# A change to a kernel

A Trainium2 kernel in raw Bass. Each change is traced through the code before it is run; then its result is given, and at the end why.

## The inputs

From the reference program:

~~~python
D_MODEL = 1024
BATCH = 1
SEQ = 256
DEPTH = 2
PLE_DIM = 256
SC_WIDTH = 512
SC_CONV = 3
GLA_HEADS = 4
GLA_DK = 64
GLA_DV = 128
GLA_GATE_RANK = 16
GLA_TAU = 16.0
GLA_CHUNK = 64
MLA_HEADS = 4
MLA_NOPE = 128
MLA_ROPE = 64
MLA_V = 128
MLA_Q_RANK = 256
MLA_KV_RANK = 128
ROPE_THETA = 10000.0
Q_BLOCK = 128
N_GROUPS = 8
EXPERTS_PER_GROUP = 8
N_EXPERTS = N_GROUPS * EXPERTS_PER_GROUP
TOP_K = 2
EXPERT_HIDDEN = 256
MOE_BLOCK = 128
DN_ALPHA = (2 * DEPTH) ** 0.25
DN_BETA = (8 * DEPTH) ** -0.25
LN_EPS = 1e-5
RMS_EPS = 1e-6
GLA_QK = GLA_HEADS * GLA_DK
GLA_VW = GLA_HEADS * GLA_DV
MLA_QK = MLA_NOPE + MLA_ROPE
MLA_VW = MLA_HEADS * MLA_V
IN_SPLIT_SIZES = (SC_WIDTH, SC_WIDTH, SC_WIDTH,
                  GLA_QK, GLA_QK, GLA_VW, GLA_GATE_RANK, GLA_VW,
                  MLA_Q_RANK, MLA_KV_RANK, MLA_ROPE,
                  D_MODEL, D_MODEL, D_MODEL)
BR_WIDTH = SC_WIDTH + GLA_VW + MLA_VW
kernel_name = "hybrid_conv_gla_mla_hmoe_deepnorm"
~~~

The reference program's inputs, by name, type and shape:

~~~text
x: float32 [1, 256, 1024]
p: float32 [2, 1, 256, 256]
positions: int32 [1, 256]
ln0_g: float32 [1024]
ln0_b: float32 [1024]
w_in: float32 [2, 1024, 6608]
w_conv: float32 [2, 3, 512]
w_gla_gate: float32 [2, 16, 256]
b_gla_gate: float32 [2, 256]
gla_norm_g: float32 [2, 128]
mla_q_norm_g: float32 [2, 256]
mla_kv_norm_g: float32 [2, 128]
w_uq: float32 [2, 256, 768]
w_ukv: float32 [2, 128, 1024]
w_br: float32 [2, 1536, 1024]
w_o: float32 [2, 1024, 1024]
ln1_g: float32 [2, 1024]
ln1_b: float32 [2, 1024]
w_grp: float32 [2, 1024, 8]
b_grp: float32 [2, 8]
w_exp: float32 [2, 1024, 8, 8]
b_exp: float32 [2, 8, 8]
w_gate: float32 [2, 64, 1024, 256]
w_up: float32 [2, 64, 1024, 256]
w_down: float32 [2, 64, 256, 1024]
ln2_g: float32 [2, 1024]
ln2_b: float32 [2, 1024]
w_ple_gate: float32 [2, 1024, 1024]
b_ple_gate: float32 [2, 1024]
w_ple_up: float32 [2, 256, 1024]
ln3_g: float32 [2, 1024]
ln3_b: float32 [2, 1024]
~~~

## The kernel

This version passes the check below. Parts that the changes do not touch are left out, as marked.

~~~python
from contextlib import ExitStack
import numpy as np
import concourse.bass as bass
from concourse import mybir
F32 = mybir.dt.float32
I32 = mybir.dt.int32
U32 = mybir.dt.uint32
ALU = mybir.AluOpType
ACT = mybir.ActivationFunctionType
AX = mybir.AxisListType
D, SEQ, DEPTH, PLE = 1024, 256, 2, 256
T, K = SEQ // 128, D // 128
SC, GH, DK, DV, LR, CH = 512, 4, 64, 128, 16, 64
TAU = 16.0
MH, NOPE, ROPE, MV, QR, KVR = 4, 128, 64, 128, 256, 128
# ... lines 16 to 22 left out
C_V = C_QK + 2 * GH * DK
C_LR = C_V + GH * DV
C_R = C_LR + LR
C_LAT = C_R + GH * DV
# ... lines 27 to 34 left out
JOBS = ["xT0_lo", "xT0_hi", "xT1_lo", "xT1_hi", "lat", "grP", "gqk", "vecT", "glr", "z", "latT", "krT", "gvQ",
        "gvR", "qn", "qr", "kn", "vv", "ktT", "ab", "qrT", "AT", "sc0", "kv0", "kv2", "sc1", "cxP", "cxQ", "pT0", "pT1",
        "glao", "uT", "yc", "none", "none"]
# ... lines 38 to 67 left out
    runs, n = [], 0
# ... lines 69 to 89 left out
        runs = [split_runs(gate[i] + up[i] + down[i]) for i in range(2)]
# ... lines 91 to 119 left out
PLAN = plan()
# ... lines 121 to 123 left out
PAIRS = (MID - 2) // 2
def build(nc, a):
    ctx = ExitStack()
    with ctx:
        def sb(name, shape, dt=F32):
            return ctx.enter_context(nc.sbuf_tensor(name, shape, dt))
        def sem(name):
            return ctx.enter_context(nc.semaphore(name))
        ring = sb("ring", [128, RING, SLOT])
        x = sb("x", [128, T, D])
        xT = sb("xT", [128, K, SEQ])
        ident = sb("ident", [128, 128])
        gmask = sb("gmask", [128, 128], I32)
        smask = sb("smask", [128, 128])
        tri = sb("tri", [128, 128])
        ones = sb("ones", [128, 128])
        iota = sb("iota", [128, NE])
        iota32m = sb("iota32m", [128, 7])
        cos = sb("cos", [128, T, ROPE // 2])
        sin = sb("sin", [128, T, ROPE // 2])
        pads = sb("pads", [128, 2560])
        qpad = pads[:, 0:1024].rearrange("p (h n) -> p h n", h=GH)
        ATm = pads[:, 1024:2048].rearrange("p (t h n) -> p t h n", t=T, h=GH)
        krp = pads[:, 2048:2560].rearrange("p (t i n) -> p t i n", t=T, i=2)
        mats = sb("mats", [128, 1288])
        wlr = mats[:, 0:128].rearrange("p (k n) -> p k n", k=K)
        gnorm = mats[:, 128:256]
        wr = mats[:, 256:832].rearrange("p (k n) -> p k n", k=K)
        br = mats[:, 832:904]
        wgg = mats[:, 1032:1288]
        vec = mats[0:65, 904:1032]
        vecT = sb("vecT", [128, 65])
        lnT = sb("lnT", [128, 16])
        st = sb("st", [128, 64])
        minus_half = sb("minus_half", [128, 8])
        st6 = sb("st6", [128, T, 2, 6])
        mv = sb("mv", [128, T, 2])
        rstd = sb("rstd", [128, T])
        NS = 19592
        S = sb("scratch", [128, NS])
        used = [0]
        def area(n):
            o = used[0]
            used[0] += n
            assert used[0] <= NS, used[0]
# ... lines 169 to 187 left out
        ke = v2(oM + 3584, 2, SEQ)
# ... lines 189 to 193 left out
        vg = v2(area(1024), T, 512)
        rs = v2(area(1024), T, GH, DV)
        oSt = area(1536)
        St = v2(oSt, 3, 2, 256)
# ... lines 198 to 201 left out
        pT0 = v2(oL, MH, SEQ)
        pT1 = v2(oL + 1024, MH, 128)
        vm = v2(area(1024), T, 512)
        oKr = area(512)
        krT = v2(oKr, 2, SEQ)
        qrT = v2(area(512), 2, SEQ)
        oS = area(1536)
        sc0 = v2(oS, MH, 128)
        sc1 = v2(oS + 512, MH, SEQ)
        qr = v2(oS, T, MH, ROPE)
        rope_tmp = [v2(oS + 512 + 256 * i, T, MH, ROPE // 2) for i in range(4)]
# ... lines 213 to 220 left out
        qnT = v2(oQ, MH, SEQ)
        ycT = v2(oQ, MH, SEQ)
        oK = area(1024)
        knT = v2(oK, MH, SEQ)
        ybT = v2(oK, GH, SEQ)
# ... lines 226 to 246 left out
        x1T = [xT[:, :, 0:128], pads[:, 0:1024].rearrange("p (k n) -> p k n", k=K)]
# ... lines 248 to 259 left out
        xgT = pads[:, 0:1024].rearrange("p (k n) -> p k n", k=K)
        ysb = mats[:, 0:1024]
        silu = pads[:, 1024:1280]
        hperm = pads[:, 1280:1536].rearrange("p (c n) -> p c n", c=2)
        hT = pads[:, 1536:1792].rearrange("p (c n) -> p c n", c=2)
        PwT = pads[:, 1792:2048]
        Psel = [pads[:, 2048 + 256 * i:2304 + 256 * i].rearrange("p (t n) -> p t n", t=T) for i in range(2)]
        lg = pads[:, 1024:1168].rearrange("p (t n) -> p t n", t=T)
        rt = pads[:, 1168:1296].rearrange("p (t n) -> p t n", t=T)
        asg = pads[:, 1296:1424].rearrange("p (t n) -> p t n", t=T)
        alpha_ident = pads[:, 1424:1552]
        big = [pads[:, 1024 * i:1024 * i + 1024].rearrange("p (a b) -> p a b", a=OVER) for i in range(2)]
# ... lines 272 to 277 left out
        ps = ctx.enter_context(nc.psum_tensor("ps", [128, 8, 512], F32))
# ... lines 279 to 317 left out
        ht_full, ht_ready = sem("ht_full"), sem("ht_ready")
        y_low, y_full, y_ready, y_high = sem("y_low_full"), sem("y_full"), sem("y_ready"), sem("y_high")
        combined, last_parts = sem("combined"), sem("last_down_third_quarter")
        last_quarter, low_combined = sem("last_down_quarter"), sem("low_combined")
        out_done = sem("out_done")
        last_half, out_half = sem("last_half"), sem("out_half")
        last_low = sem("last_product_low")
        passed = sem("waits_passed")
        power_in, power_out = sem("power_in"), sem("power_out")
        eps_added, mixed = sem("eps_added"), sem("mixed")
        first_rank, second_logits, first_P = sem("first_rank"), sem("second_logits"), sem("first_P")
        gathered_low = sem("gathered_low")
        weights_ready = sem("weights_ready")
        def bank(p, i=0):
            return 2 * (p % 4) + i
        def job(name):
            n = JOBS.index(name)
            return n % 4, len([j for j in JOBS[n % 4:n:4] if j != "none"])
        def pair(name):
            p = job(name)[0]
# ... lines 338 to 343 stand in the diff
        def wait_free(eng, name, L):
            p, i = job(name)
            eng.wait_ge(free[p], L * JOBS_OF[p] + (i + 1))
        def wait_read(eng, name, L):
            p, i = job(name)
            eng.wait_ge(free[p], L * JOBS_OF[p] + (i + 2))
        def unit_pos(name):
            return UNITS.index(name) if name in UNITS else TAIL0 + TAIL.index(name)
        def slot_ap(i):
            if i < RING:
                return ring[:, i, :]
            if i == XSLOT:
                return x.rearrange("p t d -> p (t d)")
            o = slot0 + SLOT * (i - RING)
            return S[:, o:o + SLOT]
        def run_ap(slots):
            step = slots[1] - slots[0] if len(slots) > 1 else 1
            if slots[0] < RING:
                return ring[:, slots[0]:slots[-1] + 1:step, :]
            if slots[0] == XSLOT:
                return slot_ap(XSLOT).unsqueeze(1)
# ... lines 365 to 401 left out
        def _(sp):
            def issue(q, L, src, dst):
                wait_slot(q, L)
                sp.dma_start(dst, src).then_inc(landed[PLAN[L]["slots"][q]], 16)
# ... lines 406 to 425 left out
            def rows_unit(q, L, w, r0, nk, c0, nc_):
                dst = slot_ap(PLAN[L]["slots"][q])[:, 0:nk * nc_].rearrange("p (k n) -> p k n", k=nk)
                issue(q, L, w_rows(w, L, r0, nk, c0, nc_), dst)
            def small_loads(L):
# ... lines 430 to 436 left out
                sp.dma_start(gnorm[:, :], a["gla_norm_g"][L:L + 1, :].to_broadcast([128, DV])).then_inc(small, 16)
# ... lines 438 to 443 left out
                sp.dma_start(br[:, 0:NG], a["b_grp"][L:L + 1, :].to_broadcast([128, NG])).then_inc(small, 16)
                sp.dma_start(br[:, NG:NLG], a["b_exp"][L:L + 1, :].to_broadcast([128, NE])).then_inc(small, 16)
# ... lines 446 to 450 left out
            for L in range(DEPTH):
                for q, name in enumerate(UNITS):
                    if q == 4:
                        if L == 0:
                            sp.dma_start(slot_ap(PLAN[0]["carried"]), a["ln0"].rearrange("g d -> (g d)").unsqueeze(0)
                                         .to_broadcast([128, 2 * D])).then_inc(landed[PLAN[0]["carried"]], 16)
# ... lines 457 to 461 left out
                    elif name == "uq":
                        rows_unit(q, L, a["w_uq"], 0, 2, 0, MH * (NOPE + ROPE))
                    elif name == "ukv":
                        rows_unit(q, L, a["w_ukv"], 0, 1, 0, MH * (NOPE + MV))
# ... lines 466 to 472 left out
                    elif name == "ln1":
                        issue(q, L, a["ln1"][L:L + 1, :, :].rearrange("l g d -> l (g d)")
                              .to_broadcast([128, 2 * D]), slot_ap(PLAN[L]["slots"][q]))
                def load(s, n, count, experts, arrived, step=None, skipped=0):
# ... lines 477 to 483 left out
                    src = w[bass.ds(experts[n % 4], count), :, :]
                    src = src.rearrange("e (p k) n -> p e (k n)", k=K if n < 8 else 2)
                    sp.dma_start(run_ap(PLAN[L]["slots"][q:q + count]), src).then_inc(arrived[leader_of(L, s, n)], 16)
# ... lines 487 to 534 left out
                for c, o, size in ((0, 0, D), (1, 0, 512), (1, 512, 512)):
                    for n in range(4):
# ... lines 537 to 539 left out
                        src = a["w_down"][e:e + 1, :, :].rearrange("e (p c) n -> p c (e n)", c=2)
                        sp.dma_start(slot_ap(slot)[:, D * c + o:D * c + o + size], src[:, c, o:o + size]).then_inc(
                            landed[leader_of(L, ALLG - 1, 8 + n)] if c == 0 else (last_quarter if o else last_parts), 16)
                for i, name in enumerate(TAIL):
                    q = TAIL0 + i
                    if name in ("ln2", "ln3"):
                        issue(q, L, a[name][L:L + 1, :, :].rearrange("l g d -> l (g d)")
                              .to_broadcast([128, 2 * D]), slot_ap(PLAN[L]["slots"][q]))
# ... lines 548 to 553 left out
                    elif name == "bple":
                        issue(q, L, a["b_ple_gate"][L:L + 1, :].to_broadcast([128, D]),
# ... lines 556 to 563 left out
        def _(pool):
# ... lines 565 to 572 left out
            pool.memset(ident[:, :], 0.0).then_inc(pool_chain, 1)
            pool.wait_ge(pool_chain, 1)
            pool.affine_select(out=ident[:, :], in_=ident[:, :], compare_op=ALU.not_equal, fill=1.0, base=0,
# ... lines 576 to 581 left out
            pool.memset(smask[:, :], 0.0)
# ... lines 583 to 594 left out
            c(pool.memset(pads[:, :], 0.0))
            pool.affine_select(out=gmask_f[:, :], in_=gmask_f[:, :], compare_op=ALU.is_ge, fill=0.0, base=0,
                               pattern=[[1, 128]], channel_multiplier=-1)
            pool.affine_select(out=smask[:, :], in_=smask[:, :], compare_op=ALU.is_ge, fill=-1e30, base=0,
# ... lines 599 to 606 left out
            for L in range(DEPTH):
# ... lines 608 to 611 left out
                for i in range(3):
                    for t in range(T):
                        rsqrt_of_norm(L, f"ln{i + 1}", t, 6 * L + 2 * i + t + 3)
                    if i == 1 and L + 1 < DEPTH:
                        for t in range(T):
                            wait_full(pool, f"acc{t}", L)
                        pool.memset(pads[:, :], 0.0).then_inc(pads_zero, 1)
        @block.tensor
        def _(pe):
            mm = pe.matmul
            def start_job(name, L):
                wait_free(pe, name, L)
            def end_job(name, ins):
                ins.then_inc(full[job(name)[0]], 1)
            def fm(name, units, L, nk=K, rhs=None, release=True):
# ... lines 627 to 632 left out
                for m in range(4):
                    for k in range(nk):
                        ins = mm(out[:, m * SEQ:m * SEQ + SEQ], w[k // per][:, k % per, m * 128:m * 128 + 128],
# ... lines 636 to 641 left out
            def tm_tile(name, units, L, ncols, t):
# ... lines 643 to 645 left out
                for k in range(K):
# ... lines 647 to 649 left out
                    ins = mm(half(name, t)[:, 0:ncols], xT[:, k, 128 * t:128 * t + 128], w[k // 4][:, k % 4, :],
# ... lines 651 to 666 left out
            def product(out, lhsT, rhs, more=False, signal=None):
                last = lhsT.shape[1] - 1
                for k in range(last + 1):
                    ins = mm(out, lhsT[:, k, :], rhs[:, k, :], start=(k == 0 and not more), stop=(k == last),
                             skip_group_check=True)
# ... lines 672 to 680 left out
            def keep_clock(out, n):
                for _ in range(n):
                    mm(out, ident[:, :], ident[:, :].unsqueeze(1).to_broadcast([128, out.shape[1], 128]), start=True, stop=True)
            def transposes_of_x(prefix, rnd, L, t):
                for n, part in enumerate(("lo", "hi")):
# ... lines 686 to 689 left out
                    for kk in range(4):
                        k = 4 * n + kk
                        ins = pe.transpose(half(name, 0)[:, kk * 128:kk * 128 + 128],
                                           x[:, t, k * 128:k * 128 + 128], ident[:, :])
# ... lines 694 to 699 left out
            def tm_quarter(name, unit_names, lhsT, L, t, n, between=None):
                start_job(name, L)
                for k in range(K):
# ... lines 703 to 706 left out
                    ins = mm(half(name, 0), lhsT[:, k, 128 * t:128 * t + 128], w[:, k % 4, :],
# ... lines 708 to 714 left out
            keep_clock(ps[:, 7, :].rearrange("p (a n) -> p a n", a=4), IDLE["first LayerNorm"])
            pe.wait_ge(pre_vec, 16)
            pe.transpose(ps[:, 6, 0:16], ln0rows, ident[0:16, 0:16]).then_inc(ln0_full, 1)
            keep_clock(ps[:, 7, :].rearrange("p (a n) -> p a n", a=4), IDLE["first x"])
            transposes_of_x("xT", 0, 0, 0)
            pe.wait_ge(lnT_ready, 1)
            keep_clock(ps[:, 7, :].rearrange("p (a n) -> p a n", a=4), IDLE["first xT"])
            for L in range(DEPTH):
# ... lines 723 to 740 left out
                end_job("vecT", pe.transpose(pair("vecT")[:, 0:65], vec[:, :], ident[0:65, 0:65]))
                start_job("glr", L)
                wl = wlr.rearrange("p k n -> p (k n)")
                for k in range(K):
                    j, n = k % 4, (LR if k == K - 1 else 32)
                    ins = mm(pair("glr")[32 * j:32 * j + n, 0:SEQ], wl[:, LR * k:LR * k + n], xT[:, k, :],
# ... lines 747 to 751 left out
                start_job("krT", L)
                for i in range(2):
                    for t in range(T):
                        o = i * SEQ + t * 128
                        ins = pe.transpose(pair("krT")[:, o:o + 128], krp[:, t, i, :], ident[:, :])
                end_job("krT", ins)
                wait_read(pe, "glr", L)
                start_job("z", L)
                for i in range(2):
                    ins = mm(pair("z")[:, i * SEQ:i * SEQ + SEQ], wgg[:, i * 128:i * 128 + 128], glrT,
# ... lines 762 to 766 left out
                for i in range(3):
                    for t in range(T):
                        o = i * SEQ + t * 128
                        ins = pe.transpose(pair("latT")[:, o:o + 128], lat[:, t, i * 128:i * 128 + 128], ident[:, :])
# ... lines 771 to 787 left out
                wuq = unit("uq", L)[:, 0:2 * MH * (NOPE + ROPE)].rearrange("p (k h n) -> p k h n", k=2, h=MH)
                first = True
                for h in range(MH):
                    for k in range(2):
                        ins = mm(pair("qn")[:, h * SEQ:h * SEQ + SEQ], wuq[:, k, h, 0:NOPE], cqT[:, k, :],
# ... lines 793 to 798 left out
                for t in range(T):
                    for k in range(2):
                        ins = mm(half("qr", t)[:, 0:MH * ROPE], cqT[:, k, 128 * t:128 * t + 128],
# ... lines 802 to 804 left out
                wukv = unit("ukv", L)[:, 0:MH * (NOPE + MV)].rearrange("p (h n) -> p h n", h=MH)
                start_job("kn", L)
                for h in range(MH):
                    ins = mm(pair("kn")[:, h * SEQ:h * SEQ + SEQ], wukv[:, h, 0:NOPE], ckvT, start=True, stop=True)
                end_job("kn", ins)
                start_job("vv", L)
                for t in range(T):
                    ins = mm(half("vv", t), ckvT[:, 128 * t:128 * t + 128], wukv[:, :, NOPE:NOPE + MV],
# ... lines 813 to 815 left out
                once(pe, "ktF_ready", L)
                start_job("ktT", L)
                for t in range(T):
                    for i in range(2):
                        o = (t * 2 + i) * 128
                        ins = pe.transpose(pair("ktT")[:, o:o + 128], ktF[:, i, 128 * t:128 * t + 128], ident[:, :])
                        if t == 0 and i == 0:
                            flush(ins)
                once(pe, "router_sums_ready", L)
                end_job("ktT", mm(half("ktT", 1)[:, 0:2 * NLG], ones[:, :], router_sums, start=True, stop=True))
                fm("ab", ("ab0", "ab1"), L, rhs=xT)
                once(pe, "qr_ready", L)
                start_job("qrT", L)
                for i in range(2):
                    for t in range(T):
                        o = i * SEQ + t * 128
                        ins = pe.transpose(pair("qrT")[:, o:o + 128],
                                           qr[:, t, 2 * i:2 * i + 2, :].rearrange("p h n -> p (h n)"), ident[:, :])
                        if i == 0 and t == 0:
                            flush(ins)
# ... lines 836 to 855 stand in the diff
                scores("sc0", 0, 128)
                wait_read(pe, "ktT", L)
                once(pe, "vg_ready", L)
                def increments(name, chunks):
                    start_job(name, L)
                    for c in chunks:
                        p0, t = 64 * (c % 2), c // 2
                        for i in range(2):
                            ins = mm(half(name, c % 2)[:, i * 256:i * 256 + 256], kt[p0:p0 + 64, t, i, :],
                                     vg[p0:p0 + 64, t, i * 256:i * 256 + 256], start=True, stop=True)
                    end_job(name, ins)
                increments("kv0", (0, 1))
                increments("kv2", (2,))
                scores("sc1", 1, SEQ)
                c0, c1 = quarters("ac", L)
                x0, x1 = quarters("ax", L)
                wait_unit(pe, "ac0", L)
                start_job("cxP", L)
                product(half("cxP", 0), x11, c0, False, cx_full)
                once(pe, "xs_cx_ready", L)
                once(pe, "ws_cx_ready", L)
                start_job("cxQ", L)
                product(half("cxQ", 0), xs_cx[0], blocks(t1_cx), False, cx_full)
                product(half("cxQ", 1), xs_cx[2], x0, False, cx_full)
                wait_unit(pe, "ac1", L)
                pe.wait_ge(cx_read, 3 * L + 1)
                product(half("cxP", 0), x12, c1, True, cx_full)
                once(pe, "t2_cx_ready", L)
                end_job("cxP", product(half("cxP", 1), xs_cx[1], c0))
                pe.wait_ge(cx_read, 3 * L + 2)
                product(half("cxQ", 0), xs_cx[3], x1, True, cx_full)
                once(pe, "t4_cx_ready", L)
                pe_release(1)
                pe.wait_ge(cx_read, 3 * L + 3)
                end_job("cxQ", product(half("cxQ", 1), x22, c1, True))
                pe_release(3)
                once(pe, "soft0_ready", L)
# ... lines 893 to 921 stand in the diff
                for i in range(4):
                    for t in range(T):
                        o = i * SEQ + t * 128
                        ins = pe.transpose(pair("uT")[:, o:o + 128], cx[:, t, 128 * i:128 * i + 128], ident[:, :])
                end_job("uT", ins)
                wait_read(pe, "pT0", L)
                wait_read(pe, "pT1", L)
                wait_read(pe, "vv", L)
                start_job("yc", L)
                for h in range(MH):
                    o = h * SEQ
                    ins = mm(pair("yc")[:, o:o + SEQ], vm[:, 0, h * 128:h * 128 + 128], pT0[:, h, :],
                             start=True, stop=True, skip_group_check=True)
                    if h == 0:
                        flush(ins)
                    ins = mm(pair("yc")[:, o + 128:o + 256], vm[:, 1, h * 128:h * 128 + 128], pT1[:, h, :],
                             start=False, stop=True, skip_group_check=True)
                end_job("yc", ins)
                def yb_transposes():
                    wait_read(pe, "glao", L)
                    start_job("ybT", L)
                    for h in range(GH):
                        for t in range(T):
                            o = h * SEQ + t * 128
                            ins = pe.transpose(pair("ybT")[:, o:o + 128], rs[:, t, h, :], ident[:, :])
# ... lines 947 to 1013 left out
                def merged_transposes(t, n):
# ... lines 1015 to 1017 left out
                    for kk in range(4):
                        k = 4 * n + kk
                        ins = pe.transpose(half(name, 0)[:, kk * 128:kk * 128 + 128],
                                           merged[:, t, k * 128:k * 128 + 128], ident[:, :])
# ... lines 1022 to 1040 left out
                def mixed_transposes(t, n):
# ... lines 1042 to 1044 left out
                    for kk in range(4):
                        k = 4 * n + kk
                        ins = pe.transpose(half(name, 0)[:, kk * 128:kk * 128 + 128],
                                           x[:, t, k * 128:k * 128 + 128], ident[:, :])
# ... lines 1049 to 1051 left out
                def logits(t, n):
# ... lines 1053 to 1056 left out
                    for k in range(4 * n, 4 * n + 4):
                        ins = mm(out[:, 0:NLG], x1T[t][:, k, :], wr[:, k, :], start=(k == 0), stop=(k == K - 1))
# ... lines 1059 to 1064 left out
                def rank_of_first_tile():
# ... lines 1066 to 1068 left out
                    mm(r[:, 0:NE], tri[:, :], asg[:, 0, :], start=True, stop=True, skip_group_check=True)
                    mm(r[:, NE:3 * NE], ones[:, :], asg[:, 0, :].unsqueeze(1).to_broadcast([128, 2, NE]),
                       start=False, stop=False, skip_group_check=True).then_inc(first_rank, 1)
# ... lines 1072 to 1080 left out
                def begin_acc(t):
# ... lines 1082 to 1084 left out
                    for n in range(2):
# ... lines 1086 to 1092 left out
                        ins = mm(half(f"acc{t}", n), alpha_ident, x[:, t, 512 * n:512 * n + 512],
                                 start=True, stop=True, skip_group_check=True)
# ... lines 1095 to 1102 left out
                def gather_of_first_tile():
# ... lines 1104 to 1106 left out
                    for k in range(K):
                        mm(ps[:, k // 4, (k % 4) * 128:(k % 4) * 128 + 128], xT[:, k, 0:128], Psel[0][:, 0, :],
                           start=(k % 4 == 0), stop=False, skip_group_check=True)
                def gather_of_second_tile(c):
                    pe.wait_ge(P_ready, c)
                    once(pe, "xp_ready", L)
                    for k in range(K):
                        if k == 4:
                            once(pe, "xp_high_ready", L)
                        ins = mm(ps[:, k // 4, (k % 4) * 128:(k % 4) * 128 + 128], xT[:, k, 128:256], Psel[0][:, 1, :],
                                 start=False, stop=True, skip_group_check=True)
# ... lines 1118 to 1121 left out
                keep_clock(ps[:, 7, :].rearrange("p (a n) -> p a n", a=4), IDLE["router"])
                once(pe, "asg_ready", L)
                r = half("rank", 0)
                mm(r[:, NE:2 * NE], tri[:, :], asg[:, 1, :], start=False, stop=True, skip_group_check=True)
                end_job("rank", mm(r[:, 2 * NE:3 * NE], ones[:, :], asg[:, 1, :], start=False, stop=True,
                                   skip_group_check=True))
# ... lines 1128 to 1137 left out
                def gather(c, pb):
                    pe.wait_ge(P_ready, c)
                    for k in range(K):
                        for t in range(T):
                            ins = mm(ps[:, k // 4, (k % 4) * 128:(k % 4) * 128 + 128], xT[:, k, 128 * t:128 * t + 128],
# ... lines 1143 to 1149 left out
                def gate_up(s, arrived, count, step=0, first=False, between=None, taken=None):
                    for i in range(2):
                        w = [slot_of(s, 4 * i + j, arrived, count, step).rearrange("p (k n) -> p k n", k=K)
                             for j in range(4)]
                        for k in range(K):
                            if taken is not None and i == 0 and k % 4 == 0:
                                pe.wait_ge(xg_a if k == 0 else xg_d, taken)
                            for j in range(4):
                                ins = mm(ps[32 * j:32 * j + 32, 2, i * 256:i * 256 + 256],
# ... lines 1159 to 1169 left out
                def hidden_transposes(c):
                    pe.wait_ge(h_ready, c)
                    for cc in range(2):
                        ins = pe.transpose(ps[:, 3, 128 * cc:128 * cc + 128], hperm[:, cc, :], ident[:, :])
                        if cc == 0:
                            ins.then_inc(ring_free, 1)
                    ins.then_inc(ht_full, 1)
                def weight_transposes(c, pb):
                    pe.wait_ge(ht_ready, c)
                    pe.wait_ge(weights_ready, c)
                    for t in range(T):
                        ins = pe.transpose(ps[:, 3, 256 + 128 * t:384 + 128 * t], Pw[pb][:, t, :], ident[:, :])
                    ins.then_inc(pwt_full, 1)
                def down(s, arrived, count, step=0, parted=False):
                    if parted:
                        slots = [PLAN[L]["slots"][q] for q in LAST_DOWN]
                        w = [slot_ap(slot).rearrange("p (c n) -> p c n", c=2) for slot in slots]
                        order = [(n, cc) for cc in range(2) for n in range(2)]
                    else:
                        w = [slot_of(s, 8 + j, arrived, count, step).rearrange("p (c n) -> p c n", c=2) for j in range(4)]
                        order = [(n, cc) for n in range(2) for cc in range(2)]
                    for n, cc in order:
                        if parted and (n, cc) == (0, 0):
# ... lines 1193 to 1195 left out
                        elif parted and cc == 1:
                            pe.wait_ge((last_parts, last_quarter)[n], 64 * (L + 1))
                        for j in range(4):
                            ins = mm(ps[32 * j:32 * j + 32, n, :], hT[:, cc, 32 * j:32 * j + 32],
                                     w[j][:, cc, n * 512:n * 512 + 512], start=(cc == 0), stop=(cc == 1),
                                     skip_group_check=parted)
                            if n == 1 and cc == 1 and j == 2:
                                ins.then_inc(ring_free, 3)
                        if cc == 1:
                            ins.then_inc((y_low, y_full)[n], 1)
                def combination(t, n):
                    return mm(half(f"acc{t}", n), PwT[:, 128 * t:128 * t + 128], ysb[:, n * 512:n * 512 + 512],
                              start=False, stop=True, skip_group_check=True)
# ... lines 1209 to 1228 left out
                def p_transposes():
# ... lines 1230 to 1232 left out
                    for i in range(2):
                        for t in range(T):
                            o = i * SEQ + t * 128
                            ins = pe.transpose(pair("pTr")[:, o:o + 128], pin[:, t, i * 128:i * 128 + 128], ident[:, :])
                    end_job("pTr", ins)
                def section(s0, ends):
# ... lines 1239 to 1263 left out
                    idle = ps[:, 0, 0:128].rearrange("p (a n) -> p a n", a=1)
# ... lines 1265 to 1294 left out
                def ple_up(n, t):
# ... lines 1296 to 1298 left out
                    for k in range(2):
                        ins = mm(half(f"pu{n}", t), pT[:, k, 128 * t:128 * t + 128],
# ... lines 1301 to 1320 left out
                def last_quarter_in_eighths():
                    start_job("pg11", L)
                    w = [unit(un, L).rearrange("p (k n) -> p k n", k=4) for un in pgw[2:4]]
                    for c in (slice(0, 256), slice(256, 512)):
                        for k in range(K):
                            ins = mm(half("pg11", c.start // 256)[:, c], xT[:, k, 128:256], w[k // 4][:, k % 4, c],
                                     start=(k == 0), stop=(k == K - 1), skip_group_check=True)
# ... lines 1328 to 1336 left out
        def _(act):
            ch = Chain(act, act_chain)
            link = ch.link
            def done(name, ins):
                ins.then_inc(free[job(name)[0]], 1)
            def copy_out(name, L, dst, src):
                wait_full(act, name, L)
                done(name, act.copy(dst, src))
# ... lines 1345 to 1351 left out
            act.activation(junk[:, 0, 0:1], ident[:, 0:1], ACT.Identity)
# ... lines 1353 to 1365 left out
            for L in range(DEPTH):
# ... lines 1367 to 1393 left out
                copy_out("krT", L, krT.rearrange("p a n -> p (a n)"), pair("krT")[:, 0:512])
# ... lines 1395 to 1402 left out
                copy_out("qn", L, qnT.rearrange("p a n -> p (a n)"), pair("qn"))
                copy_out("kn", L, knT.rearrange("p a n -> p (a n)"), pair("kn"))
                copy_out("ab", L, yaT.rearrange("p a n -> p (a n)"), pair("ab"))
                copy_out("qrT", L, qrT.rearrange("p a n -> p (a n)"), pair("qrT")[:, 0:512])
                for t, sct in ((0, sc0), (1, sc1)):
                    once(act, f"max{t}_ready", L)
                    for h in range(MH):
                        ins = act.activation(sct[:, h, :], sct[:, h, :], ACT.Exp, scale=SCALE,
# ... lines 1411 to 1417 left out
                copy_out("pT0", L, pT0.rearrange("p a n -> p (a n)"), pair("pT0"))
                copy_out("pT1", L, pT1.rearrange("p a n -> p (a n)"), pair("pT1")[:, 0:512])
                copy_out("uT", L, u[:, :, 2:SEQ + 2], pair("uT").rearrange("p (a n) -> p a n", a=4))
                wait_full(act, "glao", L)
                for t in range(T):
                    for h in range(GH):
                        i = 40 + 4 * t + h
                        ins = act.activation(junk_o[:, 4 * t + h, :], half("glao", t)[:, h * 128:h * 128 + 128], ACT.Square,
# ... lines 1426 to 1440 left out
                act.mul(alpha_ident, ident[:, :], ALPHA).then_inc(ev["alpha_ready"], 1)
# ... lines 1442 to 1467 left out
                def take_gather(c):
                    act.wait_ge(gathered_low, c)
                    act.copy(xgT[:, 0:4, :].rearrange("p k n -> p (k n)"), ps[:, 0, :]).then_inc(xg_a, 1)
                def take_silu(c):
                    act.wait_ge(h_full, c)
                    act.activation(silu, ps[:, 2, 0:256], ACT.Silu).then_inc(silu_ready, 1)
                def take_hidden(c):
                    act.wait_ge(ht_full, c)
                    act.copy(hT.rearrange("p c n -> p (c n)"), ps[:, 3, 0:256]).then_inc(ht_ready, 1)
                def take_down(c):
                    act.wait_ge(y_low, c)
                    act.copy(ysb[:, 0:512], ps[:, 0, :]).then_inc(y_ready, 1)
# ... lines 1480 to 1524 left out
        def _(dve):
            ch = Chain(dve, dve_chain)
            link = ch.link
            def done(name, ins):
                ins.then_inc(free[job(name)[0]], 1)
# ... lines 1530 to 1533 left out
            def ln_stats(src, t, h):
                link(dve.bn_stats(st6[:, t, h, :], src[:, t, 512 * h:512 * h + 512]))
            def moments(t):
                dve.bn_aggr(mv[:, t, :], st6[:, t, :, :]).then_inc(power_in, 1)
            def normalise_x(src, L, what, t):
                dve.wait_ge(power_out, power(L, what, t))
                dve.tensor_scalar(x[:, t, :], src[:, t, :], mv[:, t, 0:1], rstd[:, t:t + 1],
# ... lines 1541 to 1567 left out
            dve.tensor_copy(lnT[:, :], ps[:, 6, 0:16]).then_inc(lnT_ready, 1)
# ... lines 1569 to 1593 left out
            for L in range(DEPTH):
# ... lines 1595 to 1615 left out
                alone_inc(free[job("grP")[0]])
# ... lines 1617 to 1668 left out
                rv_taken(1, dve.tensor_tensor(vg[:, 1, :], rs_t[1], half("gvQ", 0), ALU.add))
                once(dve, "lnz_ready", L)
                link(dve.scalar_tensor_tensor(zb, zb, 0.0, za, ALU.min, ALU.subtract))
                for i in range(2):
                    for c in range(4):
                        o = slice(64 * c, 64 * c + 64)
# ... lines 1675 to 1680 left out
                rv_taken(2, dve.tensor_tensor(vg[:, 1, :], vg[:, 1, :], half("gvQ", 1), ALU.add))
                link(dve.tensor_tensor(wr_bias, wr, vecT[:, 25:33].unsqueeze(2).to_broadcast([128, K, NLG]), ALU.mult))
                dve.tensor_reduce(router_sums[:, 0:NLG], wr_bias.rearrange("p k n -> p n k"), AX.X, ALU.add)
                link(dve.tensor_tensor(wr, wr, vecT[:, 17:25].unsqueeze(2).to_broadcast([128, K, NLG]), ALU.mult))
# ... lines 1685 to 1690 left out
                dve.tensor_tensor(ke, qk[:, 2:4, :], E2, ALU.mult)
                for h in range(GH):
                    o = slice(64 * (h % 2), 64 * (h % 2) + 64)
                    ins = dve.tensor_tensor(qpad[o, h, :], qk[o, h // 2, :], E1[o, h // 2, :], ALU.mult)
                signal("gla_in_ready", ins)
                wait_full(dve, "gvR", L)
                dve.tensor_tensor(vg[:, 1, :], vg[:, 1, :], half("gvR", 0), ALU.add)
                link(dve.tensor_tensor(rs_t[1], rs_t[1], half("gvR", 0), ALU.add))
                alone_inc(free[job("gvR")[0]])
                rv_wait(3)
                signal("vg_ready", dve.tensor_tensor(vg[:, 0, :], rs_t[1], half("gvQ", 0), ALU.add))
# ... lines 1702 to 1705 left out
                alone_inc(free[job("gvQ")[0]])
                wait_full(dve, "qr", L)
                qv = ps[:, bank(job("qr")[0]):bank(job("qr")[0]) + 2, 0:MH * ROPE].rearrange("p t (h n) -> p t h n", h=MH)
                for t in range(T):
                    q1, q2 = qv[:, t, :, 0:32], qv[:, t, :, 32:64]
                    cb = cos[:, t, :].unsqueeze(1).to_broadcast([128, MH, 32])
                    sbb = sin[:, t, :].unsqueeze(1).to_broadcast([128, MH, 32])
# ... lines 1713 to 1724 left out
                wait_full(dve, "ktT", L)
                dve.tensor_copy(kt.rearrange("p t i n -> p (t i n)"), pair("ktT")[:, 0:512])
                sums = half("ktT", 1)
                dve.tensor_tensor(br, br, sums[:, 0:NLG], ALU.add)
                ins = dve.scalar_tensor_tensor(wr, sums[:, NLG:2 * NLG].unsqueeze(1).to_broadcast([128, K, NLG]),
                                               -1.0 / D, wr, ALU.mult, ALU.add)
                done("ktT", ins)
                wait_read(dve, "ktT", L)
                c0, c1, x0, x1 = (unit(n_, L) for n_ in ("ac0", "ac1", "ax0", "ax1"))
                all_x_sums(xs_cx, "xs_cx_ready")
                wait_unit(dve, "ac0", L)
                wait_unit(dve, "ax0", L)
                link(dve.tensor_tensor(t1_cx, x0, c0, ALU.subtract))
                wait_unit(dve, "ax1", L)
                signal("ws_cx_ready", dve.tensor_tensor(x0, x1, x0, ALU.subtract))
                def cx_wait(i):
                    dve.wait_ge(cx_full, 5 * L + i)
                def cx_taken(i, ins):
                    ins.then_inc(cx_read, 1)
                    dve.wait_ge(cx_read, 3 * L + i)
                wait_full(dve, "AT", L)
                alone(dve)
                ins = dve.copy_predicated(ATm.rearrange("p t h n -> p (t h) n"),
                                          gmask[:, :].unsqueeze(1).to_broadcast([128, T * GH, 128]),
                                          pair("AT").rearrange("p (a n) -> p a n", n=128))
# ... lines 1750 to 1760 stand in the diff
                    ins = dve.tensor_scalar(st[:, 24 + 4 * t:28 + 4 * t], st[:, 16 + 4 * t:20 + 4 * t], -SCALE, None, ALU.mult)
                    signal(f"max{t}_ready", ins)
                def normalise(t, sct, n):
                    once(dve, f"exp{t}_ready", L)
                    link(dve.reciprocal(st[:, 48 + 4 * t:52 + 4 * t], st[:, 32 + 4 * t:36 + 4 * t]))
                    for h in range(MH):
                        ins = dve.tensor_scalar(sct[:, h, :], sct[:, h, :], st[:, 48 + 4 * t + h:49 + 4 * t + h], None, ALU.mult)
                    signal(f"soft{t}_ready", ins)
                wait_read(dve, "qrT", L)
                mask_and_max(0, "sc0", sc0, 128)
                kvp = [half("kv0", 0), half("kv0", 1), half("kv2", 0)]
                wait_full(dve, "kv0", L)
                link(dve.tensor_copy(St[:, 0, :, :].rearrange("p i n -> p (i n)"), kvp[0]))
                for c in (1, 2):
                    if c == 2:
                        wait_full(dve, "kv2", L)
                    for i in range(2):
                        ins = dve.scalar_tensor_tensor(St[:, c, i, :], St[:, c - 1, i, :],
                                                       E1[:, i, 64 * c + 63:64 * c + 64],
# ... lines 1780 to 1785 left out
                normalise(0, sc0, 128)
                mask_and_max(1, "sc1", sc1, SEQ)
                cx_wait(1)
                cx_taken(1, dve.tensor_copy(cx_u, half("cxP", 0)))
                normalise(1, sc1, SEQ)
# ... lines 1791 to 1834 left out
                alone_inc(free[job("cxP")[0]])
                wait_full(dve, "cxQ", L)
                link(dve.tensor_tensor(cx_u, cx_u, half("cxQ", 1), ALU.add))
                alone_inc(free[job("cxQ")[0]])
# ... lines 1839 to 1852 left out
                def norm_gain():
                    once(dve, "silu_ready_rs", L)
                    link(dve.tensor_tensor(rs.rearrange("p t h n -> p (t h) n"), rs.rearrange("p t h n -> p (t h) n"),
                                           gnorm[:, :].unsqueeze(1).to_broadcast([128, T * GH, DV]), ALU.mult))
                def attention_out():
                    dve.wait_ge(power_out, power(L, "o"))
                    wait_full(dve, "glao", L)
                    for t in range(T):
                        for h in range(GH):
                            ins = dve.scalar_tensor_tensor(rs[:, t, h, :], half("glao", t)[:, h * 128:h * 128 + 128],
                                                           st[:, 40 + 4 * t + h:41 + 4 * t + h], rs[:, t, h, :],
                                                           ALU.mult, ALU.mult)
                    done("glao", ins)
# ... lines 1866 to 1969 left out
                for n, b in enumerate(BRANCHES):
# ... lines 1971 to 1978 left out
                    if n == 0:
                        wait_full(dve, "glao", L)
# ... lines 1981 to 2005 left out
                def residual(t, n):
                    name, o = f"wo{t}{n}", slice(512 * n, 512 * n + 512)
# ... lines 2008 to 2011 left out
                    alone_inc(free[job(name)[0]])
# ... lines 2013 to 2020 left out
                def scale_and_bias(t):
                    dve.wait_ge(x_ready, xT_turn(L, 1, t) + 1)
                    dve.wait_ge(power_out, power(L, "ln1", t))
                    for c in ((slice(0, D),) if t == 0 else (slice(0, 512), slice(512, D))):
# ... lines 2025 to 2035 left out
                def select(t):
# ... lines 2037 to 2053 left out
                    link(dve.tensor_tensor(o, lg[:, t, NG:NLG].rearrange("p (g e) -> p e g", e=EPG),
                                           rt[:, t, 32:40].unsqueeze(1).to_broadcast([128, EPG, NG]), ALU.mult))
# ... lines 2056 to 2062 left out
                    link(dve.scalar_tensor_tensor(rt[:, t, 25:27], rt[:, t, 20:21].to_broadcast([128, 2]), float(EPG),
# ... lines 2064 to 2076 left out
                def one_hot(t, col, pb):
                    o = Psel[pb][:, t, :].rearrange("p (j r) -> p j r", j=4)
                    iota_b = iota[:, 0:32].unsqueeze(1).to_broadcast([128, 4, 32])
                    return dve.tensor_tensor(o, rankx[:, t, col].unsqueeze(2).to_broadcast([128, 4, 32]), iota_b,
# ... lines 2081 to 2090 left out
                one_hot(0, slice(0, 4), 0).then_inc(first_P, 1)
# ... lines 2092 to 2098 left out
                one_hot(1, slice(0, 4), 0).then_inc(P_ready, 1)
# ... lines 2100 to 2109 left out
                def weigh_P(col, pb):
                    for t in range(T):
                        ins = dve.tensor_tensor(Pw[pb][:, t, :].rearrange("p (j r) -> p j r", j=4),
                                                Psel[pb][:, t, :].rearrange("p (j r) -> p j r", j=4),
                                                wx[:, t, col].unsqueeze(2).to_broadcast([128, 4, 32]), ALU.mult)
# ... lines 2115 to 2126 left out
                weigh_P(slice(0, 4), 0)
                def table():
                    i16 = iota[:, 0:OVER].unsqueeze(2).to_broadcast([128, OVER, NE])
                    def over_e(ap):
                        return ap.unsqueeze(1).to_broadcast([128, OVER, NE])
# ... lines 2132 to 2139 left out
                    link(dve.tensor_tensor(big[0], over_e(iota[:, :]),
                                           ov[:, 0, :].unsqueeze(2).to_broadcast([128, OVER, NE]), ALU.is_equal))
# ... lines 2142 to 2148 left out
                def take_gather(c):
                    dve.wait_ge(gathered, c)
                    dve.tensor_copy(xgT[:, 4:8, :].rearrange("p k n -> p (k n)"), ps[:, 1, :]).then_inc(xg_d, 1)
                def take_hidden(c):
                    dve.wait_ge(silu_ready, c)
                    dve.tensor_tensor(hperm.rearrange("p c q -> p q c"), silu.rearrange("p (q c) -> p q c", c=2),
                                      ps[:, 2, 256:512].rearrange("p (q c) -> p q c", c=2), ALU.mult).then_inc(h_ready, 1)
                def take_PwT(c):
                    dve.wait_ge(pwt_full, c)
                    dve.tensor_copy(PwT, ps[:, 3, 256:512]).then_inc(pwt_ready, 1)
                def take_down(c):
                    dve.wait_ge(y_full, c)
                    dve.tensor_copy(ysb[:, 512:1024], ps[:, 1, :]).then_inc(y_high, 1)
# ... lines 2162 to 2167 left out
                def section(s0, m0):
                    c0 = L * ALLG + s0
                    take_gather(c0 + 1)
                    build_P(slice(4 * m0 + 4, 4 * m0 + 8), 1, c0 + 2)
                    weigh_P(slice(4 * m0 + 4, 4 * m0 + 8), 1)
# ... lines 2173 to 2221 left out
                build_P(slice(4 * MID, 4 * MID + 4), 0, L * ALLG + MID + OVERG + 1)
                weigh_P(slice(4 * MID, 4 * MID + 4), 0)
# ... lines 2224 to 2231 left out
                for t in range(T):
# ... lines 2233 to 2237 left out
                    dve.sem_inc(free[job(f"acc{t}")[0]], 1)
# ... lines 2239 to 2245 left out
                def ple(t, n, stats=True):
                    o, name = slice(512 * n, 512 * n + 512), f"pg{t}{n}"
# ... lines 2248 to 2256 left out
                def last_ple():
                    for i in range(2):
                        c = slice(256 * i, 256 * i + 256)
# ... lines 2260 to 2274 left out
                def final_norm(t):
# ... lines 2276 to 2279 left out
                    for n in range(2):
                        o = slice(512 * n, 512 * n + 512)
# ... lines 2282 to 2328 left out
~~~

## The check

Each version is built for the chip and then run in the instruction-level simulator with its race detector on. The run must end, and the outputs must be finite and agree with the reference within bounds. A version can fail by a data race, a semaphore race, a deadlock, NaN or inf, wrong values, a read of memory that it has not written, or a refusal by the build. The simulator fills memory that was never written with NaN and refuses most reads of bytes that still belong to an earlier tile. The race detector takes semaphore waits and drains, with what follows from them, as order. Queue order serves between TensorE's matmuls and transposes, except in the row-tile case below; on another engine it does not order a compute instruction's write after an earlier compute instruction's read, whatever the distance. It also counts as data races, when nothing orders them, two engines on one PSUM bank and 32-partition quadrant, reads included; two matmuls from different row tiles of one tiling mode into one bank and quadrant; and two Pool instructions in which different Q7 cores both read or both write the same 16 partitions, the cores being counted from each operand's start partition. A wait on an engine's compute instruction covers its earlier compute instructions. Most reads of SBUF or PSUM bytes last written under another tensor's name are refused, padding included.

## Change 1, to the kernel above

~~~diff
--- before.py
+++ after.py
@@ -338,6 +338,8 @@
             return ps[:, 2 * p:2 * p + 2, :].rearrange("p a b -> p (a b)")
         def half(name, i):
             return ps[:, 2 * job(name)[0] + i, :]
+        def place(h):
+            return 2 * (h % 2) + h // 2
         def wait_full(eng, name, L):
             p, i = job(name)
             eng.wait_ge(full[p], L * JOBS_OF[p] + (i + 1))
@@ -836,20 +838,21 @@
                 end_job("qrT", ins)
                 once(pe, "gla_in_ready", L)
                 start_job("AT", L)
-                for t in range(T):
-                    for h in range(GH):
-                        o = (t * GH + h) * 128
-                        ins = mm(pair("AT")[:, o:o + 128], ke[:, h // 2, 128 * t:128 * t + 128],
-                                 qpad[:, h, 128 * t:128 * t + 128], start=True, stop=True)
+                for t, h in ((0, 0), (1, 1), (0, 2), (1, 3), (0, 1), (1, 0), (0, 3), (1, 2)):
+                    o, rows_of_h = (t * GH + h) * 128, slice(64 * (h % 2), 64 * (h % 2) + 64)
+                    ins = mm(pair("AT")[:, o:o + 128], ke[rows_of_h, h // 2, 128 * t:128 * t + 128],
+                             qpad[rows_of_h, h, 128 * t:128 * t + 128], start=True, stop=True)
                 end_job("AT", ins)
                 def scores(name, t, nkeys):
                     start_job(name, L)
                     for h in range(MH):
-                        o = h * nkeys
-                        mm(pair(name)[:, o:o + nkeys], qnT[:, h, 128 * t:128 * t + 128], knT[:, h, 0:nkeys],
-                           start=True, stop=False)
-                        ins = mm(pair(name)[:, o:o + nkeys], qrT[:, h // 2, 128 * t:128 * t + 128],
-                                 krT[:, h % 2, 0:nkeys], start=False, stop=True)
+                        o = (h // 2) * nkeys
+                        mm(half(name, h % 2)[:, o:o + nkeys], qnT[:, h, 128 * t:128 * t + 128], knT[:, h, 0:nkeys],
+                           start=(h < 2), stop=False, skip_group_check=True)
+                    for h in range(MH):
+                        o, rows_of_h = (h // 2) * nkeys, slice(64 * (h % 2), 64 * (h % 2) + 64)
+                        ins = mm(half(name, h % 2)[:, o:o + nkeys], qrT[rows_of_h, h // 2, 128 * t:128 * t + 128],
+                                 krT[rows_of_h, h % 2, 0:nkeys], start=False, stop=True, skip_group_check=True)
                     end_job(name, ins)
                 for n in ("qn", "kn", "qrT", "krT"):
                     wait_read(pe, n, L)
@@ -893,29 +896,28 @@
                 once(pe, "soft1_ready", L)
                 start_job("pT0", L)
                 for h in range(MH):
-                    ins = pe.transpose(pair("pT0")[:, h * SEQ:h * SEQ + 128], sc0[:, h, :], ident[:, :])
+                    ins = pe.transpose(pair("pT0")[:, h * SEQ:h * SEQ + 128], sc0[:, place(h), :], ident[:, :])
                     if h == 0:
                         flush(ins)
-                    ins = pe.transpose(pair("pT0")[:, h * SEQ + 128:h * SEQ + 256], sc1[:, h, 0:128], ident[:, :])
+                    ins = pe.transpose(pair("pT0")[:, h * SEQ + 128:h * SEQ + 256], sc1[:, place(h), 0:128], ident[:, :])
                 end_job("pT0", ins)
                 start_job("pT1", L)
                 for h in range(MH):
-                    ins = pe.transpose(pair("pT1")[:, h * 128:h * 128 + 128], sc1[:, h, 128:256], ident[:, :])
+                    ins = pe.transpose(pair("pT1")[:, h * 128:h * 128 + 128], sc1[:, place(h), 128:256], ident[:, :])
                 end_job("pT1", ins)
                 wait_read(pe, "AT", L)
                 wait_read(pe, "kv2", L)
                 start_job("glao", L)
                 for t in range(T):
                     for h in range(GH):
-                        o = half("glao", t)[:, h * 128:h * 128 + 128]
-                        ins = mm(o, ATm[:, t, h, :], vg[:, t, h * 128:h * 128 + 128], start=True, stop=True,
-                                 skip_group_check=True)
-                        for cc in range(2):
-                            c = 2 * t + cc
-                            if c:
-                                ins = mm(o[64 * cc:64 * cc + 64, :], qpad[:, h, 64 * c:64 * c + 64],
-                                         St[:, c - 1, h // 2, (h % 2) * 128:(h % 2) * 128 + 128],
-                                         start=False, stop=True, skip_group_check=True)
+                        mm(half("glao", t)[:, h * 128:h * 128 + 128], ATm[:, t, h, :], vg[:, t, h * 128:h * 128 + 128],
+                           start=(h == 0), stop=False, skip_group_check=True)
+                for h in range(GH):
+                    for c in (1, 2, 3):
+                        t, p0 = c // 2, 64 * (c % 2)
+                        ins = mm(half("glao", t)[p0:p0 + 64, h * 128:h * 128 + 128], qpad[:, h, 64 * c:64 * c + 64],
+                                 St[:, c - 1, h // 2, (h % 2) * 128:(h % 2) * 128 + 128],
+                                 start=False, stop=True, skip_group_check=True)
                 end_job("glao", ins)
                 once(pe, "u_ready", L)
                 start_job("uT", L)
@@ -1750,11 +1752,13 @@
                 done("AT", ins)
                 def mask_and_max(t, name, sct, n):
                     wait_full(dve, name, L)
-                    src = pair(name)[:, 0:MH * n].rearrange("p (h n) -> p h n", h=MH)
+                    p2 = 2 * job(name)[0]
+                    src = ps[:, p2:p2 + 2, 0:2 * n].rearrange("p b (h n) -> p b h n", h=2)
+                    dst = sct.rearrange("p (b h) n -> p b h n", b=2)
                     if t == 1:
-                        dve.tensor_copy(sct[:, :, 0:128], src[:, :, 0:128])
-                    ins = dve.tensor_tensor(sct[:, :, n - 128:n], src[:, :, n - 128:n],
-                                            smask[:, :].unsqueeze(1).to_broadcast([128, MH, 128]), ALU.add)
+                        dve.tensor_copy(dst[:, :, :, 0:128], src[:, :, :, 0:128])
+                    ins = dve.tensor_tensor(dst[:, :, :, n - 128:n], src[:, :, :, n - 128:n],
+                                            smask[:, :].unsqueeze(1).unsqueeze(1).to_broadcast([128, 2, 2, 128]), ALU.add)
                     done(name, ins)
                     wait_read(dve, name, L)
                     link(dve.tensor_reduce(st[:, 16 + 4 * t:20 + 4 * t], sct, AX.X, ALU.max))
~~~

### Trace

1. The hunks, in order.
   - `place(h)` is new: it maps heads 0,1,2,3 to 0,2,1,3.
   - AT: eight matmuls are reordered, and both operands are cut to 64 partitions, rows 0-63 or 64-127 by `h % 2`. The two banks of pair("AT") are written.
   - `scores`: heads go to bank `h % 2` at column `(h // 2) * nkeys`. The qn·kn part runs first, then the rope part over 64 rows, with new start flags.
   - pT0/pT1: sc0/sc1 are read through `place(h)`.
   - glao: `start` is set only at h == 0 of each t, and the St products follow all the ATm products.
   - `mask_and_max`: source and destination become 4-D, per bank.

2. AT values. `qpad[o, h, :]` is written only on `o = slice(64 * (h % 2), ...)`, and the other rows come from the `pads` memset to zero. The 64 rows dropped therefore contributed zero. `ke[rows_of_h, h // 2]` and `qpad[rows_of_h, h]` start at the same partition, 0 or 64, as row tiling needs. Each product is start and stop over its own 128 columns. A later start clears bits only, so finished columns keep their data. The values are right.

3. AT banks. The pair is 1024 columns, `o = (t * GH + h) * 128`. With t = 0, o is 0..384, the first bank; with t = 1, o is 512..896, the second bank. AT is index 21 in JOBS, pair 1, so these are banks 2 and 3. The loop runs as follows:
   - (0,0): rows 0-63, bank 2, columns 0-127
   - (1,1): rows 64-127, bank 3
   - (0,2): rows 0-63, bank 2, columns 256-383
   - (1,3): rows 64-127, bank 3
   - (0,1): rows 64-127, bank 2, columns 128-255
   - (1,0): rows 0-63, bank 3
   - (0,3): rows 64-127, bank 2
   - (1,2): rows 0-63, bank 3
   
   Every product has M = 128, so each one writes all four quadrants of its bank.

4. Does anything order (0,2) in row tile 0 before (0,1) in row tile 64, both into bank 2? Between them stands only (1,3), with no wait, semaphore or drain. `start_job("AT", L)` precedes the loop, and `end_job("AT", ins)` increments after the last product. The check accepts queue order between TensorE instructions except across row tiles, and the Trainium skill's PSUM page says different row tiles cannot access one bank at the same time, with software left to synchronise them. All eight use one shape, 64 rows by 128 columns, hence one tiling mode.

5. Could the alternation be enough? Neighbours do fall into different banks: (0,0) with (1,1), and (0,2) with (1,3). At the turn, (1,3) in row tile 64 stands between (0,2) and (0,1). The skill's TensorE page reports that matmuls start and end in program order, so silicon may well not collide here. That still gives no completion edge before the next row tile starts writing, and the stated rule excludes queue order across row tiles. Bank 3 has the same shape: (1,3) rows 64-127, then (1,0) rows 0-63. The pair of accesses stays unordered.

6. How do the other row-tiled products of the kernel treat banks? `increments` uses `p0 = 64 * (c % 2)` and writes `half(name, c % 2)`: rows 0-63 go to one bank and rows 64-127 to the other. There each bank sees one row tile within a job. AT after the change breaks that separation, because both parities of h land in each bank.

7. `scores`, sc0 with nkeys 128: heads 0 and 2 go to the first bank at columns 0 and 128, heads 1 and 3 to the second. For sc1, nkeys 256, the offsets are 0 and 256, ending at 512, one full bank. `start=(h < 2)` starts once per bank; heads 2 and 3 find clear bits and overwrite. The rope products use start=False and accumulate. Even heads use rows 0-63 into bank 0 of the pair, odd heads rows 64-127 into bank 1, so each bank gets one row tile. The full-height products before them are of another tiling mode. This place closes.

8. `scores` operands. qrT block `h // 2` is the transpose of heads 2i and 2i+1 side by side, so head h sits on rows 64·(h%2). krT is read at block `h % 2` on the same rows; the lines filling krp are left out, but the earlier full-height product with that block needed the key on exactly those rows, or the other head of qrT would have entered the sum. Values hold.

9. `mask_and_max`: `src` is `ps[:, p2:p2+2, 0:2n]`, bank b, inner index h//2. `dst` is `sct` seen as (b h), index 2b + h//2. Head 1 is b = 1, inner 0, index 2, and `place(1)` is 2; head 2 gives 1, head 3 gives 3. Maxima, exponentials and sums run by position, so they follow. One input is in PSUM and one in SBUF, partition plus three dims: legal for VectorE. Both pT0 and pT1 read through `place(h)` and write at h, restoring the order.

10. glao: for each t, the h = 0 product clears the bank's bits in all quadrants, and h = 1..3 overwrite clear columns. The St products have c = 1, 2, 3 on partitions 64, 0, 64 of banks t = 0, 1, 1, with start=False, so they add. They are column tiles with full 128 rows, for which queue order serves. No `start` comes after the sums began, so nothing is lost.

11. Forecast. Scores, `place`, the mask and glao hold; the values of AT hold as well. The fault is in AT: banks 2 and 3 are each written from row tiles 0 and 64 with no synchronisation inside the job. It is present on every schedule and first met at (0,1) in the first layer. The expected report is a data race on a PSUM bank. The one doubt is whether the detector grants order to matmuls a step apart.

Verdict before the run: it fails with a data race (chance of passing: 17 in 100).

### Result

The version failed with a data race.

~~~text
PsumBankConflict: PSUM bank conflict (core 0): PE WRITE(ps) and the earlier PE WRITE(ps) both use PSUM bank 2, partitions 0-31, and nothing orders them: the earlier instruction is PE instruction #181 and engine PE is only synchronized with PE instructions through #137. PSUM collision: two Tensor Engine matmuls from different row tiles (stationary operands at SBUF partitions 0 and 64, tiling mode 64x128) write the same PSUM bank quadrant (partitions 0-127 and 0-127) without ordering. The PE array runs different row tiles of one tiling mode concurrently; on trn2 this is NRT error 1004 (PSUM_COLLISION) at 4 or more fp32 columns per matmul and silently wrong sums at 1-2 columns.
Prior Instruction I-2105 :  PE Matmult out=[dt.float32@ps_set+1280:[[4096, 128], [1, 128]]] in=[dt.float32@pads_set+512:[[2560, 64], [1, 128]], dt.float32@scratch_set+3840:[[19592, 64], [1, 128]]] start_tensor_calc=True stop_tensor_calc=True tile_size=(64, 128) tile_position=(0, 0) 
Current Instruction I-2107 :  PE Matmult out=[dt.float32@ps_set+1152:[[4096, 128], [1, 128]]] in=[dt.float32@pads_set+164096:[[2560, 64], [1, 128]], dt.float32@scratch_set+1257472:[[19592, 64], [1, 128]]] start_tensor_calc=True stop_tensor_calc=True tile_size=(64, 128) tile_position=(64, 0) 
~~~

## Trying a fix

Steps 3 and 4 of the trace found this fault. Instruction I-2105, tile position (0, 0), and I-2107, tile position (64, 0), are (0,2) and (0,1), both into bank 2. The repair tried here gives each bank one row tile and carries the new places into glao.

~~~diff
--- before.py
+++ after.py
@@ -840,5 +840,5 @@
                 start_job("AT", L)
                 for t, h in ((0, 0), (1, 1), (0, 2), (1, 3), (0, 1), (1, 0), (0, 3), (1, 2)):
-                    o, rows_of_h = (t * GH + h) * 128, slice(64 * (h % 2), 64 * (h % 2) + 64)
+                    o, rows_of_h = (4 * (h % 2) + 2 * t + h // 2) * 128, slice(64 * (h % 2), 64 * (h % 2) + 64)
                     ins = mm(pair("AT")[:, o:o + 128], ke[rows_of_h, h // 2, 128 * t:128 * t + 128],
                              qpad[rows_of_h, h, 128 * t:128 * t + 128], start=True, stop=True)
@@ -911,5 +911,5 @@
                 for t in range(T):
                     for h in range(GH):
-                        mm(half("glao", t)[:, h * 128:h * 128 + 128], ATm[:, t, h, :], vg[:, t, h * 128:h * 128 + 128],
+                        mm(half("glao", t)[:, h * 128:h * 128 + 128], ATm[:, h % 2, 2 * t + h // 2, :], vg[:, t, h * 128:h * 128 + 128],
                            start=(h == 0), stop=False, skip_group_check=True)
                 for h in range(GH):
~~~

Bank 2 now receives only even heads from rows 0-63 and bank 3 only odd heads from rows 64-127. The eight places remain distinct. The masked copy is the same for every block, so it needs no edit, and glao reads the matching block. The risk is a left-out reader of ATm, or a second fault in scores or glao that the first race hid; the printed lines show neither, so passing is likely. Chance of passing: 88 in 100.

The patched version passed the check.

The run confirms the regrouping: within AT, even heads write bank 2 from rows 0-63 and odd heads bank 3 from rows 64-127, and `glao` reads the same blocks. The patch cures the fault and gives up nothing of the change, with no added wait. The offset and the `ATm` index passed together; neither was tested alone. The patched version was not run on a chip.

## Why change 1 failed

The deciding rule is in the check and the message: queue order does not separate row tiles of one tiling mode on one bank and quadrant. The Trainium skill's PSUM page likewise leaves it to software to synchronise different row tiles on one bank. In the earlier passing kernel the AT products used all 128 rows, so that job had only one row tile.

The PSUM page records error 1004 for such writes when concurrent. The TensorE page says matmuls start and end in program order, and whether this spaced pair overlaps on a chip was not run.

The trace in hindsight. Step 4 decided it, on the bank list of step 3, and step 11 forecast the report. Recounted, the offsets and banks of steps 3, 7, 9 and 10 hold. The doubt of step 11, whether a matmul between the two grants order, is settled for the detector: it does not. Step 5's remark that silicon "may well not collide here" stays not run, and its premise does not carry it: by the TensorE page, matmuls of different row tiles can overlap in time although they start and end in program order. Step 8 rested partly on the left-out lines that fill `krp`; the patched version keeps those score products unchanged and passed.

To carry over. When matmuls are cut to operands of 64 or 32 rows, list for each one its row tile and its PSUM bank and quadrants: without a wait or a drain that orders the writes, a bank quadrant must receive only one row tile of a tiling mode, and alternating banks between neighbours does not order the later return to a bank.
